# A change to a kernel

A Trainium2 kernel in raw Bass. Each change is traced through the code before it is run; then its result is given, and at the end why.

## The inputs

From the reference program:

~~~python
D_MODEL = 2048
BATCH = 1
SEQ = 256
DEPTH = 1
GLA_HEADS = 4
GLA_KEY_DIM = D_MODEL // 2
GLA_VALUE_DIM = D_MODEL
GLA_HEAD_K = GLA_KEY_DIM // GLA_HEADS
GLA_HEAD_V = GLA_VALUE_DIM // GLA_HEADS
GK_RANK = 16
GATE_LOGIT_NORMALIZER = 16.0
CHUNK = 64
CONV_WIDTH = D_MODEL
CONV_K = 3
FFN_HIDDEN = ((8 * D_MODEL + 3 * 256 - 1) // (3 * 256)) * 256
EPS = 1e-6
IN_SPLITS = [
    GLA_KEY_DIM,
    GLA_KEY_DIM,
    GLA_VALUE_DIM,
    GLA_VALUE_DIM,
    GK_RANK,
    CONV_WIDTH,
    CONV_WIDTH,
    CONV_WIDTH,
    D_MODEL,
    D_MODEL,
]
IN_COLS = int(sum(IN_SPLITS))
SPLIT_IDX = [int(i) for i in np.cumsum(IN_SPLITS)[:-1]]
HYENA_WIDTH = 1024
CONV_WIDTH_2 = 3
FILTER_EMB_DIM = 33
FILTER_HIDDEN = 64
DECAY_TARGET = 1e-2
FAST_DECAY_PCT = 0.3
SLOW_DECAY_PCT = 1.5
DECAY_SHIFT = 0.05
N_HEADS = 8
QK_NOPE_DIM = 128
QK_ROPE_DIM = 64
V_HEAD_DIM = 128
Q_LORA_RANK = 512
KV_LORA_RANK = 256
ROPE_THETA = 10000.0
Q_BLOCK = 128
ATTN_WIDTH = N_HEADS * V_HEAD_DIM
def setup_inputs(seed=0):
    out = dict(first_inputs(seed))
    for name, value in second_inputs(seed + 1).items():
        if name != "x":
            out[name + "_2"] = value
    return out
def setup_inputs(seed=0):
    import zlib
    import numpy as np
    out = dict(_drawn_inputs(seed))
    spreads = {}
    factors = {'b_gk_up': 2.764,
     'gla_norm_w': 5.776,
     'ffn_norm_w': 2.753,
     'hyena_conv_b_2': 2.846,
     'filt_b1_2': 3.19,
     'filt_b2_2': 2.746,
     'ffn_conv_b_2': 4.978}
    for name, (base, spread) in spreads.items():
        noise = np.random.default_rng([zlib.crc32(name.encode()), seed]).standard_normal(out[name].shape)
        drawn = base * np.exp(spread * noise) if base else spread * noise
        out[name] = __import__('jax').numpy.asarray(drawn.astype(out[name].dtype))
    for name, factor in factors.items():
        out[name] = (out[name] * factor).astype(out[name].dtype)
    return out
~~~

## The kernel

This version passes the check below. Parts that the changes do not touch are left out, as marked.

~~~python
from contextlib import ExitStack, contextmanager
import numpy as np
import concourse.bass as bass
from concourse import mybir
F32 = mybir.dt.float32
F32R = mybir.dt.float32r
ALU = mybir.AluOpType
ACT = mybir.ActivationFunctionType
AX = mybir.AxisListType
P = 128
D = 2048
S = 256
# ... lines 13 to 19 left out
RAW = 4
SPLIT = 2
# ... lines 22 to 55 left out
        self.engine, self.sem, self.n, self.run = engine, sem, 0, 0
# ... lines 57 to 68 left out
        self.n, self.run = first + count * per, 0
def k_blocks(u, run=0):
# ... lines 71 to 86 left out
HY = 1024
HT = HY // P
LQ, LKV = 512, 256
QT, KVT = LQ // P, LKV // P
NH = 8
ROPE = 64
QK_SCALE = (P + ROPE) ** -0.5
# ... lines 94 to 98 left out
U_UK = U_UQ + 3
# ... lines 100 to 102 left out
U_FF2 = U_WO2 + DT
COLS = 4
# ... lines 105 to 120 left out
def build_program(nc, d, out):
    ctx = ExitStack()
    with ctx:
        base = -(-nc.sbuf_base // 32) * 32
        def at(name, offset, shape, dt=F32):
            return nc.alloc_sbuf_tensor_at(name, shape, dt, offset=base + offset)
        KB = 1024
        raw = at("raw", 0, [P, RAW, 2048])
        w_hi = at("w_hi", 32 * KB, [P, SPLIT, 2048], F32R)
        w_lo = at("w_lo", 48 * KB, [P, SPLIT, 2048], F32R)
        h = at("h", 64 * KB, [P, DT, S])
        xa = at("xa", 80 * KB, [P, DT, 2 * S], F32R)
# ... lines 133 to 141 left out
        A = misc + 12 * KB
# ... lines 143 to 209 left out
        h_tok = at("h_tok", 64 * KB, [P, COLS, 2, 512])
        x_attn = at("x_attn", A + 32 * KB, [P, HT, 2 * S], F32R)
        x_hyena = at("x_hyena", A, [P, HT, 2 * S], F32R)
        sq_attn = at("sq_attn", B, [P, HT, S])
        sq_hyena = at("sq_hyena", A + 48 * KB, [P, HT, S])
# ... lines 215 to 220 stand in the diff
        ff_end = at("ff_end", A + 68 * KB, [P, 2, 512])
        squares = at("squares", misc + 4 * KB, [P, 512])
        diag = at("diag", misc + 8 * KB, [P, 2, P])
        first_row = at("first_row", A + 44 * KB, [P, D])
# ... lines 225 to 232 left out
        r_mix = at("r_mix", A + 83 * KB, [P, 2])
# ... lines 234 to 240 left out
        aux = ctx.enter_context(nc.psum_tensor("aux", [P, 4, 512], F32))
        def sem(name):
            return ctx.enter_context(nc.semaphore(name))
# ... lines 244 to 251 left out
        raw_loaded = [sem(f"raw_loaded{r}") for r in range(RAW)]
        hi_made = sem("hi_made")
        lo_made = sem("lo_made")
# ... lines 255 to 340 left out
        attn_lo = sem("attn_lo")
# ... lines 342 to 350 left out
        hyena_sum = sem("hyena_sum")
        hyena_root = sem("hyena_root")
        row_loaded = sem("row_loaded")
        half_done = sem("half_done")
        mix_squared = sem("mix_squared")
        mix_mean = sem("mix_mean")
        mix_root = sem("mix_root")
        ff_mean = sem("ff_mean")
# ... lines 359 to 368 stand in the diff
        z_squared = sem("z_squared")
        diag_made = sem("diag_made")
        r_spread = sem("r_spread")
# ... lines 372 to 375 left out
        def column(name, tile):
            return vec[:, bass.ds(VEC[name] + tile, 1)]
        def bank(t):
            return (t + 3) % 4
        def hyena_unit(n):
            u, t = (U_HY + n, T_HY + n) if n < N_HY else (U_HY2 + n - N_HY, T_HY2 + n - N_HY)
            return u, t, n + HT if n < 2 * HT else n - 2 * HT
        LATENTS = ((0, QT), (QT, QT + KVT))
        def next_unit(u, run):
            return isinstance(run, int) and U_FF2 <= u + run < U_FF2 + 2
# ... lines 386 to 396 stand in the diff
            return run + (u - 1)
        block = ctx.enter_context(nc.Block())
        @block.sync
        def _(sp):
            def load_x(g):
                sp.dma_start(h[:, 4 * g:4 * g + 4], d["x"][:, 4 * g:4 * g + 4]).then_inc(x_loaded[g], 16)
            def unit(u, run, src, index, width):
                if u >= RAW:
                    sp.wait_ge(lo_made, made(u - RAW, run))
                sp.dma_start(raw[:, u % RAW, 0:width], src[index][:, 0:width]).then_inc(raw_loaded[u % RAW], 16)
            def load(u0, src, n, width):
                with sp.Fori(0, n // 4) as i:
# ... lines 409 to 411 left out
            sp.dma_start(raw[:, 0, 0:GK_COLS], d["w_gk_low"]).then_inc(raw_loaded[0], 16)
            for g in range(4):
                part_ = slice(512 * g, 512 * (g + 1))
                sp.dma_start(raw[:, 1, part_], d["w_in"][0][:, part_]).then_inc(raw_loaded[1] if g == 3 else first_loaded[g], 16)
# ... lines 416 to 418 left out
            sp.dma_start(ones[:], d["ones"]).then_inc(consts_loaded, 16)
            unit(3, 0, d["w_in"], 2, 2048)
            sp.dma_start(vec[:, DT:NVEC], d["vec"][:, DT:NVEC]).then_inc(vec_loaded, 16)
            sp.dma_start(w_gk[:], d["w_gk_up"]).then_inc(consts_loaded, 16)
            unit(4, 0, d["w_in"], 3, 2048)
            sp.dma_start(reset[:], d["reset"]).then_inc(consts_loaded, 16)
            sp.dma_start(ident[:], d["ident"]).then_inc(consts_loaded, 16)
            sp.dma_start(mask_s[:], d["mask"]).then_inc(consts_loaded, 16)
            load(5, d["w_in"][4:], 124, 2048)
            load(U_WO, d["w_out"], 16, 2048)
            for g in range(GROUPS):
                load(U_FF1 + g * FF_UNITS, d["w_gate_up"][g], 2 * GT, 2048)
                if g == 0:
                    sp.wait_ge(op_lo, 3 * DT)
                    sp.dma_start(first_row[:], d["first_row"]).then_inc(first_row_loaded, 16)
                load(U_FF1 + g * FF_UNITS + 2 * GT, d["w_down"][g], 2 * DT, KD * P)
            sp.wait_ge(op_lo, 2 * DT)
            sp.dma_start(rope[:], d["rope"]).then_inc(tables_loaded, 16)
            sp.dma_start(rot[:], d["rot"]).then_inc(tables_loaded, 16)
# ... lines 438 to 445 left out
            sp.wait_ge(lo_used, U_HY2)
            for buffer, name in ((f_in, "f_in"), (w_f1, "w_f1"), (w_f2, "w_f2"), (f_col, "f_col"), (w_f3, "w_f3")):
                sp.dma_start(buffer[:], d[name]).then_inc(filt_loaded, 16)
            load(U_HY2 + 8, rest[8:], 4, 2048)
            sp.wait_ge(attn_scores, NH)
            sp.dma_start(window[0][:], d["window"][:, 0]).then_inc(win_loaded[0], 16)
            unit(U_HY2 + 12, 0, rest, 12, 2048)
            unit(U_HY2 + 13, 0, rest, 13, 2048)
            sp.wait_ge(attn_read, NH)
            sp.wait_ge(filt_sin, 2)
            sp.dma_start(window[1][:], d["window"][:, 1]).then_inc(win_loaded[1], 16)
            sp.dma_start(dft[:], d["dft"]).then_inc(dft_loaded, 16)
            sp.dma_start(idft[:], d["idft"]).then_inc(dft_loaded, 16)
            for n in range(14, 20):
# ... lines 460 to 469 stand in the diff
                u0 = U_FF2 + g * FF2_UNITS
# ... lines 471 to 478 stand in the diff
                        unit(u0 + 2 * GT + j, 2 * DOWN * i, d["w_down_2"][g], 2 * DOWN * i + j, 1024 if j % DOWN == DOWN - 1 else 2048)
            for n in range(2 * COLS):
                c, g = n // COLS, n % COLS
                sp.wait_ge(fin_made, n + 1)
                sp.dma_start(out[c, :, g * 512:(g + 1) * 512], h_tok[:, g, c]).then_inc(out_stored, 16)
            sp.wait_ge(out_stored, 16 * 2 * COLS)
        @block.scalar
        def _(act):
            step = Steps(act, act_step)
            act.dma_start(vec[:, 0:DT], d["vec"][:, 0:DT]).then_inc(gain_loaded, 16)
            def settle():
                act.sem_inc(act_settled, 1)
            def split(u, run=0):
                if k_blocks(u, run) is None:
                    return
                kt = k_blocks(u, run)
                act.wait_ge(raw_loaded[u % RAW], run * 4 + 16 * (u // RAW + 1))
                if u >= SPLIT:
# ... lines 497 to 503 stand in the diff
                act.wait_ge(acc_free, run + (t + (3 if n == 1 else 4)))
                if n == 1:
                    act.activation(small[:, b % 2], acc[:, b, S:2 * S], ACT.Copy).then_inc(small_made, 1)
                else:
                    act.activation(small[:], acc[:, b:b + 2, S:2 * S], ACT.Copy).then_inc(small_made, 2)
            def prepare(function):
                step.wait()
                step(act.activation(spare[:], column("eps", 0), function))
# ... lines 512 to 515 left out
            step(act.activation(spare[:], spare[:], ACT.Copy))
            act.wait_ge(gain_loaded, 16)
            for g in range(4):
                act.wait_ge(x_loaded[g], 16)
                for m in range(4 * g, 4 * g + 4):
                    act.activation(xa[:, m, 0:S], h[:, m], ACT.Copy, scale=column("mix_norm_w", m)).then_inc(op_hi, 1)
                if g == 0:
                    act.wait_ge(raw_loaded[0], 16)
                    act.activation(w_hi[:, 0, 0:GK_COLS], raw[:, 0, 0:GK_COLS], ACT.Copy).then_inc(hi_made, 1)
                if g < 3:
                    act.wait_ge(first_loaded[g], 16)
                else:
                    act.wait_ge(raw_loaded[1], 16)
                part_ = slice(512 * g, 512 * (g + 1))
                act.activation(w_hi[:, 1, part_], raw[:, 1, part_], ACT.Copy).then_inc(hi_made if g == 3 else first_hi, 1)
# ... lines 531 to 533 left out
            def gates(piece):
# ... lines 535 to 548 left out
                if piece == 12:
                    step.wait()
                    act.activation(e_nb[:], e_nb[:], ACT.Exp, scale=-1.0 / GATE_NORM).then_inc(gate_out, 1)
# ... lines 552 to 560 left out
            act.activation(rstd_t[:], aux[:, 0, 0:S:P], ACT.Copy).then_inc(turned_read, 1)
            with act.Fori(0, HEADS // 2) as i:
                for g in range(2):
# ... lines 564 to 568 left out
                    for c in range(2):
                        act.activation(v_tok[:, bass.ds(2 * i + g, 1), c], acc[:, bank(T_V + 2 * g + c)], ACT.Copy,
                                       scale=rstd_t[:, c:c + 1]).then_inc(small_made, 1)
            def head_part(hd, slot):
# ... lines 573 to 579 left out
                if slot == 6:
                    act.wait_ge(o_scale, hd + 1)
                    act.wait_ge(o_squared, 2 * hd + 2)
                    for c in range(2):
                        act.activation(o_n[:, c], aux[:, c], ACT.Copy, scale=o_rstd[:, c:c + 1]).then_inc(o_read, 1)
# ... lines 585 to 602 left out
            with act.Fori(0, DT // 2) as i:
                for p in range(2):
# ... lines 605 to 612 left out
                    act.activation(xb[:, bass.ds(2 * i + p, 1), 0:S], yb[:, bass.ds(2 * i + p, 1)], ACT.Copy).then_inc(op_hi, 1)
            with act.Fori(0, DT // 4) as i:
                for j in range(4):
# ... lines 616 to 620 left out
                    act.activation(xa[:, bass.ds(4 * i + j, 1), 0:S], tmp[:, 2], ACT.Copy).then_inc(op_hi, 1)
            for g in range(GROUPS):
                u0, t0 = U_FF1 + g * FF_UNITS, T_FF1 + g * FF_TILES
                v0, g0 = 3 * DT + g * GT, 2 * DT + 2 + g * GT
                def gated(run, pairs, ahead=0):
                    for p in range(2):
# ... lines 627 to 636 left out
                        act.activation(hid[:, bass.ds(pairs + p, 1), 0:S], tmp[:, 3], ACT.Copy).then_inc(op_hi, 1)
# ... lines 638 to 679 left out
            def root_of(made_, number, into, mean, done):
                act.wait_ge(made_, number)
                act.activation(into, mean, ACT.Sqrt, bias=column("eps", 0)).then_inc(done, 1)
# ... lines 683 to 695 left out
            def stage_heads(i):
                act.activation(qh[:], q_n[:, 2 * i:2 * i + 2], ACT.Copy).then_inc(head_q, 1)
                act.activation(kh[:], k_n[:, 2 * i:2 * i + 2], ACT.Copy).then_inc(head_q, 1)
            def mixer_part(s):
# ... lines 700 to 702 left out
                if s == 2:
                    for n, (a, b) in enumerate(LATENTS):
                        act.wait_ge(lat_norm, n + 1)
                        act.activation((cq_s if n == 0 else ckv_s)[:, :, 0:S], lat[:, a:b], ACT.Copy).then_inc(lat_hi, 1)
# ... lines 707 to 709 left out
                if 5 <= s < 13:
                    i = (s - 5) // 2
                    for e in range(2):
                        if s % 2:
                            act.wait_ge(attn_peak, 2 * i + (e + 1))
                            for c in range(2):
                                act.activation(prob[:, e, c], aux[:, e, c * S:(c + 1) * S], ACT.Exp, bias=peak[:, e, c:c + 1],
                                               scale=QK_SCALE, accum_out=rows[:, e, c:c + 1]).then_inc(attn_exp, 1)
                        else:
                            act.wait_ge(attn_turned, 2 * i + (e + 1))
                            act.activation(prob_t[:, e], aux[:, 2 - 2 * e], ACT.Copy).then_inc(attn_probt, 1)
# ... lines 721 to 726 left out
                if s in (16, 17):
                    for n in (2 * (s - 16), 2 * (s - 16) + 1):
                        act.wait_ge(k_spec_made, n + 1)
                        act.activation(spec[:, :, n // 2, n % 2 * 512:n % 2 * 512 + 512], aux[:, n % 2 * 2:n % 2 * 2 + 2],
                                       ACT.Copy).then_inc(k_copied, 1)
                if s == 18:
                    for c in range(2):
                        act.wait_ge(u_turned, c + 1)
                        act.activation(u_tok[:, c], aux[:, 2 * c:2 * c + 2], ACT.Copy).then_inc(u_copied, 1)
                if s == 1:
                    for c in range(2):
                        act.activation(h_tok[:, :, c], h_tok[:, :, c], ACT.Copy, scale=r_h[:, c:c + 1]).then_inc(h_scaled, 1)
                if s == 21:
                    act.wait_ge(spec_ready, 4)
                    act.activation(sq_attn[:], q_n[:], ACT.Square, scale=HY ** -0.5).then_inc(attn_squared, 1)
                if s == 22:
                    for k in range(HT):
                        act.activation(x_attn[:, k, 0:S], q_n[:, k], ACT.Copy, scale=column("attn_out_gain", k)).then_inc(attn_hi, 1)
            for n in range(3 * HT):
# ... lines 746 to 749 left out
                if n == N_HY - 1:
# ... lines 751 to 758 left out
                    for u in range(U_UV, U_HY2):
                        split(u + 2)
                        for c in range(2):
                            act.wait_ge(lo_used, u + 1)
                            act.activation(v2[:, c, (u - U_UV) * 512:(u - U_UV + 1) * 512], acc[:, bank(t)], ACT.Copy)\
                               .then_inc(small_made, 2 if t == T_HY2 - 2 else 1)
                            t += 1
            def hyena_high(a, b):
                for k in range(a, b):
                    act.activation(x_hyena[:, k, 0:S], xh[:, 2 * HT + k], ACT.Copy, scale=column("hyena_out_gain", k)).then_inc(hyena_hi, 1)
            def attn_branch(q):
# ... lines 770 to 772 left out
                for c in range(2):
                    act.activation(branch[:, q, c], acc[:, bank(t + c)], ACT.Copy, scale=r_attn[:, c:c + 1]).then_inc(acc_free, 1)
            def mix_square(q, c):
                act.wait_ge(acc_free, T_WO2 + 2 * q + c + 5)
                if q > COLS or c:
                    act.wait_ge(mix_squared, 2 * (q - COLS) + c)
                act.activation(squares[:], branch[:, q - COLS, c], ACT.Square, scale=D ** -0.5,
                               accum_out=s_mix[:, c, q - COLS:q - COLS + 1]).then_inc(mix_squared, 1)
# ... lines 781 to 783 left out
            act.activation(sq_hyena[:], xh[:, 2 * HT:3 * HT], ACT.Square, scale=HY ** -0.5).then_inc(hyena_squared, 1)
            hyena_high(0, 4)
            split(U_WO2 + 3)
            hyena_high(4, HT)
            root_of(attn_sum, 1, r_attn[:], aux[:, 0, 0:2], attn_root)
            attn_branch(0)
            act.sem_inc(small_made, 4 * COLS)
            for q in range(1, COLS):
                split(U_WO2 + 2 * q + 2)
                split(U_WO2 + 2 * q + 3)
# ... lines 794 to 806 stand in the diff
            mix_square(6, 1)
            mix_square(7, 0)
            def z_high(i):
# ... lines 810 to 822 stand in the diff
            split(U_FF2 + 2)
            z_high(6)
            z_high(7)
            for i in range(2 * COLS):
                c, g = i // COLS, i % COLS
# ... lines 828 to 834 stand in the diff
            prepare(ACT.Gelu_apprx_tanh)
            for g in range(GROUPS):
                u0, t0 = U_FF2 + g * FF2_UNITS, T_FF2 + g * FF2_TILES
                v0, g0 = V_FF2 + g * GT, G_FF2 + g * GT
                def gated(run, pairs, ahead=1, last=False):
                    for p in range(2):
# ... lines 841 to 850 left out
                        act.activation(hid[:, bass.ds(pairs + p, 1), 0:S], tmp[:, 3], ACT.Copy).then_inc(op_hi, 1)
# ... lines 852 to 859 left out
                def out_square(c, k):
# ... lines 861 to 863 left out
                    act.activation(squares[:], ff_out[:, c, k], ACT.Square, scale=D ** -0.5,
# ... lines 865 to 867 left out
                for c in range(COLS):
                    for j in range(DOWN):
                        split(u1 + DOWN * c + j + 2)
                    for k in range(2):
                        if g == 0:
                            if k == 0:
                                act.wait_ge(lo_used, u1 + DOWN * (c + 1))
                            act.activation(ff_out[:, c, k], acc[:, bank(t1 + 2 * c + k)], ACT.Copy).then_inc(acc_free, 1)
                            if c == k == 1:
                                act.sem_inc(small_made, 2 * COLS)
# ... lines 878 to 882 left out
        def _(pool):
            def fold(tiles, made, number, order):
                into = tiles[:, 4 * order[0]:4 * order[0] + 4]
                for n, g in enumerate(order[1:]):
                    pool.wait_ge(made, n + 2)
# ... lines 888 to 894 left out
                pool.tensor_tensor(sq[:], h[:, bass.ds(i, 1)], h[:, bass.ds(i, 1)], ALU.mult).then_inc(pool_step, 1)
                pool.wait_ge(pool_step, 2 * i + 2)
                pool.tensor_tensor(ssum[:], ssum[:], sq[:], ALU.add).then_inc(pool_step, 1)
# ... lines 898 to 925 stand in the diff
            def split(u, run=0):
                if k_blocks(u, run) is None:
                    return
                kt = k_blocks(u, run)
                dve.wait_ge(hi_made, made(u, run))
# ... lines 931 to 937 stand in the diff
                    step.wait()
                dve.wait_ge(small_made, run + (t + n))
                if n == 1:
# ... lines 941 to 954 left out
            dve.sem_inc(op_f32, DT)
            dve.wait_ge(gain_loaded, 16)
            for g in range(4):
                for m in range(4 * g, 4 * g + 4):
                    dve.wait_ge(op_hi, m + 1)
                    dve.scalar_tensor_tensor(xa[:, m, S:2 * S], h[:, m], column("mix_norm_w", m), xa[:, m, 0:S],
                                             ALU.mult, ALU.subtract).then_inc(op_lo, 1)
                if g == 0:
                    dve.wait_ge(hi_made, 1)
                    dve.tensor_tensor(w_lo[:, 0, 0:GK_COLS], raw[:, 0, 0:GK_COLS], w_hi[:, 0, 0:GK_COLS], ALU.subtract).then_inc(lo_made, 1)
                if g < 3:
                    dve.wait_ge(first_hi, g + 1)
                else:
                    dve.wait_ge(hi_made, 2)
                part_ = slice(512 * g, 512 * (g + 1))
                dve.tensor_tensor(w_lo[:, 1, part_], raw[:, 1, part_], w_hi[:, 1, part_], ALU.subtract).then_inc(lo_made if g == 3 else first_lo, 1)
# ... lines 971 to 983 left out
            def gates(piece):
# ... lines 985 to 1004 left out
                if piece == 9:
# ... lines 1006 to 1008 left out
                    dve.tensor_tensor(e_end[:].rearrange("p t (n c) -> p (t n) c", c=CH), ends, chunks, ALU.subtract).then_inc(gate_in, 1)
# ... lines 1010 to 1013 left out
            def stage(hd):
# ... lines 1015 to 1027 left out
                dve.sem_inc(staged, 1)
# ... lines 1029 to 1040 left out
            with dve.Fori(0, HEADS // 2) as i:
                for g in range(2):
                    for m in range(4):
                        if m == 3:
                            dve.wait_ge(small_made, 4 * i + (T_V + 2 * g + 2))
                            dve.sem_inc(acc_free, 2)
# ... lines 1047 to 1093 left out
            with step.loop(DT // 2, 6) as i:
                for p in range(2):
# ... lines 1096 to 1109 left out
                    dve.tensor_tensor(xb[:, m, S:2 * S], yb[:, m], xb[:, m, 0:S], ALU.subtract).then_inc(op_lo, 1)
            with step.loop(DT // 4, 0) as i:
                for j in range(4):
# ... lines 1113 to 1116 left out
                    dve.tensor_scalar(tmp[:, 2], h[:, m], column("ffn_norm_w", 4 * i + j), None, ALU.mult).then_inc(op_f32, 1)
# ... lines 1118 to 1311 left out
            def mixer_part(s):
# ... lines 1313 to 1327 left out
                if s == 2:
                    for n, (a, b) in enumerate(LATENTS):
# ... lines 1330 to 1332 left out
                        dve.tensor_tensor(dst[:, :, S:2 * S], lat[:, a:b], dst[:, :, 0:S], ALU.subtract).then_inc(lat_lo, 1)
# ... lines 1334 to 1348 left out
                if s == 16:
                    step.wait()
                    u = xh[:, 2 * HT:3 * HT]
                    dve.tensor_tensor(u, u, xh[:, HT:2 * HT], ALU.mult).then_inc(u_ready, 1)
# ... lines 1353 to 1360 left out
                if s == 22:
                    dve.wait_ge(conv_biased, HT)
                    gated_conv(0, 6)
                if s == 23:
                    for k in range(HT):
                        dve.wait_ge(attn_hi, k + 1)
                        dve.scalar_tensor_tensor(x_attn[:, k, S:2 * S], q_n[:, k], column("attn_out_gain", k), x_attn[:, k, 0:S],
                                                 ALU.mult, ALU.subtract).then_inc(attn_lo, 1)
            for n in range(3 * HT):
# ... lines 1370 to 1375 left out
                step(dve.tensor_scalar(xh[:, k], tmp[:, 2], column("hyena_conv_w", k + 3 * HT), column("hyena_conv_b", k),
                                       ALU.mult, ALU.add))
                step.wait()
                step(dve.scalar_tensor_tensor(xh[:, k, 1:S], tmp[:, 2, 0:S - 1], column("hyena_conv_w", k),
                                              xh[:, k, 1:S], ALU.mult, ALU.add))
                step.wait()
                step(dve.scalar_tensor_tensor(xh[:, k, 0:S - 1], tmp[:, 2, 1:S], column("hyena_conv_w", k + 6 * HT),
# ... lines 1383 to 1392 left out
            def hyena_low(a, b):
                for k in range(a, b):
                    dve.wait_ge(hyena_hi, k + 1)
                    dve.scalar_tensor_tensor(x_hyena[:, k, S:2 * S], xh[:, 2 * HT + k], column("hyena_out_gain", k), x_hyena[:, k, 0:S],
                                             ALU.mult, ALU.subtract).then_inc(hyena_lo, 1)
# ... lines 1398 to 1403 left out
            hyena_low(4, HT)
            folded_squares(sq_hyena, hyena_squared, hyena_folded)
            split(U_WO2 + 4)
            split(U_WO2 + 5)
# ... lines 1408 to 1413 stand in the diff
                t, b = T_WO2 + 2 * q + c, branch[:, q - COLS, c]
                if q == 2 * COLS - 1 and c == 0:
                    dve.wait_ge(half_done, 1)
                else:
                    dve.wait_ge(lo_used, U_WO2 + 2 * q + 2)
                if q == COLS and c == 0:
                    step.wait()
                    dve.wait_ge(acc_free, T_WO2 + 2 * COLS + 4)
                dve.scalar_tensor_tensor(b, acc[:, bank(t)], r_hyena[:, c:c + 1], b, ALU.mult, ALU.add).then_inc(acc_free, 1)
            def branch_gain(q, c):
                g = q - COLS
                dve.wait_ge(row_loaded, 16)
                dve.wait_ge(mix_squared, 2 * g + c + 1)
                step(dve.tensor_tensor(branch[:, g, c], branch[:, g, c], post_row[:, g * 512:(g + 1) * 512], ALU.mult))
            def mix_sum(c):
                dve.wait_ge(mix_squared, 2 * COLS - 1 + c)
                dve.tensor_reduce(r_mix[:, c:c + 1], s_mix[:, c], AX.X, ALU.add).then_inc(mix_mean, 1)
            def mix_rstd(c):
                dve.wait_ge(mix_root, c + 1)
                dve.reciprocal(r_mix[:, c:c + 1], r_mix[:, c:c + 1]).then_inc(mix_rstd_made, 1)
            def residual(i):
                c, g = i // COLS, i % COLS
# ... lines 1436 to 1446 stand in the diff
            dve.wait_ge(h_scaled, 2)
            split(U_WO2 + 10)
            split(U_WO2 + 11)
            hyena_branch(4, 0)
            hyena_branch(4, 1)
            split(U_WO2 + 12)
            branch_gain(4, 0)
            branch_gain(4, 1)
            split(U_WO2 + 13)
            hyena_branch(5, 0)
            hyena_branch(5, 1)
# ... lines 1458 to 1480 stand in the diff
            dve.wait_ge(ff_root, 1)
            step(dve.reciprocal(r_ff[:], r_ff[:]))
            step.wait()
            for c in range(2):
                dve.tensor_scalar(diag[:, c], ident[:], r_ff[:, c:c + 1], None, ALU.mult).then_inc(diag_made, 1)
            split(U_FF2 + 3)
# ... lines 1487 to 1489 left out
            for g in range(GROUPS):
                u0, t0 = U_FF2 + g * FF2_UNITS, T_FF2 + g * FF2_TILES
                v0, g0 = V_FF2 + g * GT, G_FF2 + g * GT
                def gated(run, pairs, ahead=0):
                    for p in range(2):
# ... lines 1495 to 1500 left out
                        step(dve.tensor_scalar(tmp[:, 2], tmp[:, 0], column("ffn_conv_w", k + FT), column("ffn_conv_b", k), ALU.mult, ALU.add))
                        step.wait()
                        step(dve.scalar_tensor_tensor(tmp[:, 2, 1:S], tmp[:, 0, 0:S - 1], column("ffn_conv_w", k), tmp[:, 2, 1:S], ALU.mult, ALU.add))
                        step.wait()
                        dve.scalar_tensor_tensor(tmp[:, 2, 0:S - 1], tmp[:, 0, 1:S], column("ffn_conv_w", k + 2 * FT), tmp[:, 2, 0:S - 1],
# ... lines 1506 to 1511 left out
                        dve.tensor_tensor(hid[:, m, S:2 * S], tmp[:, 3], hid[:, m, 0:S], ALU.subtract).then_inc(op_lo, 1)
# ... lines 1513 to 1527 left out
                def out_gain(c, k):
                    if c == 0 and k == 0:
                        dve.wait_ge(row_loaded, 32)
# ... lines 1531 to 1542 left out
                for c in range(COLS):
# ... lines 1544 to 1547 left out
                    if g and c < COLS - 1:
                        for k in range(2):
                            out_sum(c, k)
                        dve.sem_inc(acc_free, 2)
# ... lines 1552 to 1563 left out
        def _(pe):
            def high(u, run, bnk, x, kt, k0=0, first=True, ready=None):
                pe.wait_ge(hi_made, made(u, run))
# ... lines 1567 to 1572 left out
            def low(u, run, bnk, x, kt, k0=0, final=True):
                pe.wait_ge(lo_made, run + (u + 1))
# ... lines 1575 to 1582 left out
            def first_two(u, t, x, v0, groups):
                for start, end in groups:
                    pe.wait_ge(op_lo, v0 + end)
                    for j in range(2):
                        if start == 0:
                            pe.wait_ge(acc_free, t + j + 1)
                            pe.wait_ge(hi_made, u + j + 1)
# ... lines 1590 to 1594 left out
                        if start == 0:
                            pe.wait_ge(lo_made, u + j + 1)
# ... lines 1597 to 1601 left out
            def by_tokens(u, t, x, k0, n, first, final, tokens=(0, 1), release=True, ready=None, between=None):
                pe.wait_ge(hi_made, made(u, 0))
# ... lines 1604 to 1615 left out
                pe.wait_ge(lo_made, made(u, 0))
# ... lines 1617 to 1624 left out
            def settle():
                pe.sem_inc(pe_settled, 1)
# ... lines 1627 to 1785 left out
            def latent_projections():
                t = T_UQ
                for u in range(U_UQ, U_UV):
                    x, kt = (cq_s, QT) if u < U_UK else (ckv_s, KVT)
                    pe.wait_ge(lat_lo, 1 if u < U_UK else 2)
                    pe.wait_ge(hi_made, u + 1)
# ... lines 1792 to 1797 left out
                    pe.wait_ge(lo_made, u + 1)
# ... lines 1799 to 1805 left out
                for u in range(U_UV, U_HY2):
                    pe.wait_ge(acc_free, t + 2)
                    pe.wait_ge(hi_made, u + 1)
# ... lines 1809 to 1815 left out
                    pe.wait_ge(lo_made, u + 1)
# ... lines 1817 to 1862 left out
            def spectrum(n, inputs, made):
# ... lines 1864 to 1867 left out
                last.then_inc(made, 1)
# ... lines 1869 to 1929 left out
            for n in range(3 * HT):
                u, t, _ = hyena_unit(n)
                mixer_part(n)
                unit(u, 0, t, 0, xa)
# ... lines 1934 to 1940 left out
            for q in range(2 * COLS):
                t = T_WO2 + 2 * q
                pe.wait_ge(acc_free, t + 2)
                x, name = (x_attn, attn_lo) if q < COLS else (x_hyena, hyena_lo)
# ... lines 1945 to 1949 left out
                if q == 0:
                    pe.wait_ge(conv_biased, HT)
                    token_sums(aux[:, 0, 0:2], sq_attn[:, 0], attn_folded, attn_sum)
                if q == 1:
# ... lines 1954 to 1960 stand in the diff
                    last = pe.transpose(aux[:, i % 4, k * P:(k + 1) * P], h_tok[:, g, c, k * P:(k + 1) * P], ident[:])
                last.then_inc(z_turned, 1)
            u, t = U_WO2 + 14, T_WO2 + 14
            by_tokens(u, t, x_hyena, 0, 4, True, False, tokens=(0,), release=False)
            by_tokens(u + 1, t, x_hyena, 4, 4, False, True, tokens=(0,), release=False).then_inc(half_done, 1)
            by_tokens(u, t, x_hyena, 0, 4, True, False, tokens=(1,))
            by_tokens(u + 1, t, x_hyena, 4, 4, False, True, tokens=(1,), between=lambda: turn_z(0))
# ... lines 1968 to 1973 stand in the diff
                    if i == 0:
                        pe.wait_ge(acc_free, T_FF2 + j + 1)
                        pe.wait_ge(hi_made, made(u, 0))
                    for k in range(4 * g, 4 * g + 4):
                        x = xa[:, k].rearrange("p (a s) -> p a s", a=2)[:, :, c * P:(c + 1) * P]
                        last = pe.matmul(dst[:, :, c * P:(c + 1) * P], hi_part(u, 0)[:, k * P:(k + 1) * P], x, start=(i == 0 and k == 0), stop=False)
                    if i == 2 * COLS - 1:
                        last.then_inc(hi_used, 1)
                    if i == COLS:
                        pe.wait_ge(lo_made, made(u, 0))
                    if c:
                        for k in range(4 * g, 4 * g + 4):
                            last = pe.matmul(dst[:, 1], lo_part(u, 0)[:, k * P:(k + 1) * P], xa[:, k, 0:S], start=False, stop=(k == DT - 1))
# ... lines 1987 to 1993 left out
            for g in range(GROUPS):
                u0, t0 = U_FF2 + g * FF2_UNITS, T_FF2 + g * FF2_TILES
                if g == 0:
                    unit(u0 + 2, 0, t0 + 2, 0, xa)
# ... lines 1998 to 2002 left out
                    unit(u0 + 3, 0, t0 + 3, 0, xa)
# ... lines 2004 to 2120 left out
~~~

## The check

Each version is built for the chip and then run in the instruction-level simulator with its race detector on. The run must end, and the outputs must be finite and agree with the reference within bounds. A version can fail by a data race, a semaphore race, a deadlock, NaN or inf, wrong values, a read of memory that it has not written, or a refusal by the build. The simulator fills memory that was never written with NaN and refuses most reads of bytes that still belong to an earlier tile.

## Change 1, to the kernel above

~~~diff
--- before.py
+++ after.py
@@ -215,6 +215,7 @@
         post_row = at("post_row", A + 16 * KB, [P, D])
         next_hi = at("next_hi", A + 24 * KB, [P, 2, 2048], F32R)
         next_lo = at("next_lo", A + 40 * KB, [P, 2, 2048], F32R)
+        ahead_raw = at("ahead_raw", A + 48 * KB, [P, 2048])
         branch = at("branch", A + 60 * KB, [P, COLS, 2, 512])
         ff_out = at("ff_out", A + 44 * KB, [P, COLS, 2, 512])
         last_row = at("last_row", A + 60 * KB, [P, D])
@@ -359,10 +360,11 @@
         ff_root = sem("ff_root")
         out_mean = sem("out_mean")
         out_root = sem("out_root")
-        gain_made = sem("gain_made")
-        pool_scaled = sem("pool_scaled")
+        ahead_loaded = sem("ahead_loaded")
+        ahead_hi = sem("ahead_hi")
+        ahead_lo = sem("ahead_lo")
         mix_rstd_made = sem("mix_rstd_made")
-        z_made = [sem("z_made0"), sem("z_made1")]
+        z_made = sem("z_made")
         z_turned = sem("z_turned")
         z_hi = sem("z_hi")
         z_lo = sem("z_lo")
@@ -386,11 +388,13 @@
         def hi_part(u, run):
             return next_hi[:, u + run - U_FF2] if next_unit(u, run) else w_hi[:, u % SPLIT]
         def lo_part(u, run):
-            return next_lo[:, u + run - U_FF2] if next_unit(u, run) else w_lo[:, u % SPLIT]
+            return next_lo[:, U_FF2 + 1 - (u + run)] if next_unit(u, run) else w_lo[:, u % SPLIT]
         def made(u, run):
             if next_unit(u, run):
                 return u + run
             return U_FF2 + 2 if isinstance(run, int) and u + run == U_FF2 - 1 else run + (u + 1)
+        def splits(u, run):
+            return 2 if isinstance(run, int) and u + run == U_FF2 + 1 else 1
         def consumed(u, run):
             if isinstance(run, int) and U_FF2 <= u + run < U_FF2 + 4:
                 return (U_WO2 + 8, U_WO2 + 8, U_FF2 - 1, U_FF2)[u + run - U_FF2]
@@ -460,10 +464,15 @@
                 unit(U_HY2 + n, 0, rest, n, 2048)
             for n in range(DT):
                 unit(U_WO2 + n, 0, d["w_out_2"], n, 2048)
+                if n == 8:
+                    sp.wait_ge(hyena_sum, 1)
+                    sp.dma_start(ahead_raw[:], d["w_up"][0][0]).then_inc(ahead_loaded, 16)
                 if n == 11:
                     sp.wait_ge(hyena_lo, HT)
                     sp.dma_start(post_row[:], d["post_row"]).then_inc(row_loaded, 16)
-            for u in range(U_FF2, U_FF2 + 4):
+            sp.wait_ge(lo_made, made(U_FF2 - RAW, 0))
+            sp.sem_inc(raw_loaded[U_FF2 % RAW], 16)
+            for u in range(U_FF2 + 1, U_FF2 + 4):
                 unit(u, 0, d["w_up"][0], u - U_FF2, 2048)
             load(U_FF2 + 4, d["w_up"][0][4:], 2 * GT - 4, 2048)
             for g in range(GROUPS):
@@ -471,8 +480,7 @@
                 if g:
                     load(u0, d["w_up"][g], 2 * GT, 2048)
                 else:
-                    sp.wait_ge(z_made[0], 2)
-                    sp.wait_ge(z_made[1], 2 * COLS - 2)
+                    sp.wait_ge(z_made, 2 * COLS)
                     sp.dma_start(last_row[:], d["last_row"]).then_inc(row_loaded, 16)
                 with sp.Fori(0, 2) as i:
                     for j in range(2 * DOWN):
@@ -497,7 +505,7 @@
                     act.wait_ge(hi_used, consumed(u, run))
                     if not next_unit(u, run):
                         act.wait_ge(lo_made, made(u - SPLIT, run))
-                act.activation(hi_part(u, run)[:, 0:kt * P], raw[:, u % RAW, 0:kt * P], ACT.Copy).then_inc(hi_made, 1)
+                act.activation(hi_part(u, run)[:, 0:kt * P], raw[:, u % RAW, 0:kt * P], ACT.Copy).then_inc(hi_made, splits(u, run))
             def mixed(t, run, done, n=1):
                 b = bank(t)
                 act.wait_ge(lo_used, done)
@@ -794,13 +802,16 @@
                 if q == 2:
                     root_of(hyena_sum, 1, r_hyena[:], aux[:, 0, 2:4], hyena_root)
                 attn_branch(q)
+                if q == 2:
+                    act.wait_ge(attn_lo, HT)
+                    act.wait_ge(ahead_loaded, 16)
+                    act.activation(next_hi[:, 0], ahead_raw[:], ACT.Copy).then_inc(ahead_hi, 1)
             for q in range(COLS, 2 * COLS - 2):
                 split(U_WO2 + 2 * q + 2)
                 split(U_WO2 + 2 * q + 3)
                 mix_square(q, 0)
                 mix_square(q, 1)
             split(U_WO2 + 14)
-            split(U_FF2)
             split(U_FF2 + 1)
             split(U_WO2 + 15)
             mix_square(6, 0)
@@ -810,13 +821,12 @@
                 c, g = i // COLS, i % COLS
                 act.wait_ge(z_turned, i + 1)
                 for k in range(4):
-                    last = act.activation(xa[:, 4 * g + k, c * P:(c + 1) * P], aux[:, i % 4, k * P:(k + 1) * P], ACT.Copy,
-                                          scale=column("pre_ffn_gain", 4 * g + k))
-                last.then_inc(z_hi, 1)
+                    act.activation(xa[:, 4 * g + k, c * P:(c + 1) * P], aux[:, i % 4, k * P:(k + 1) * P], ACT.Copy,
+                                   scale=column("pre_ffn_gain", 4 * g + k)).then_inc(z_hi, 1)
             root_of(mix_mean, 1, r_mix[:, 0:1], r_mix[:, 0:1], mix_root)
             z_high(0)
+            mix_square(7, 1)
             z_high(1)
-            mix_square(7, 1)
             root_of(mix_mean, 2, r_mix[:, 1:2], r_mix[:, 1:2], mix_root)
             for i in range(2, 6):
                 z_high(i)
@@ -828,7 +838,7 @@
                 if i:
                     act.wait_ge(z_squared, i)
                 else:
-                    act.wait_ge(z_made[1], 2 * COLS - 2)
+                    act.wait_ge(z_made, 2 * COLS)
                 act.activation(squares[:], h_tok[:, g, c], ACT.Square, scale=D ** -0.5, accum_out=s_ff[:, c, g:g + 1]).then_inc(z_squared, 1)
             root_of(ff_mean, 1, r_ff[:], r_ff[:], ff_root)
             split(U_FF2 + 3)
@@ -898,28 +908,6 @@
             pool.wait_ge(lat_norm, 2)
             pool.memset(k_pad[0][ROPE:P], 0.0).then_inc(pad_cleared, 1)
             pool.memset(k_pad[1][0:ROPE], 0.0).then_inc(pad_cleared, 1)
-            def branch_gain(q, c):
-                g = q - COLS
-                pool.wait_ge(row_loaded, 16)
-                pool.wait_ge(mix_squared, 2 * g + c + 1)
-                pool.tensor_tensor(branch[:, g, c], branch[:, g, c], post_row[:, g * 512:(g + 1) * 512], ALU.mult).then_inc(gain_made, 1)
-            def residual(i):
-                c, g = i // COLS, i % COLS
-                b = branch[:, g, c]
-                pool.wait_ge(mix_rstd_made, c + 1)
-                if g >= 2:
-                    pool.wait_ge(gain_made, (2, 4)[c] if g == 3 else (1, 3)[c])
-                pool.tensor_scalar(b, b, r_mix[:, c:c + 1], None, ALU.mult).then_inc(pool_scaled, 1)
-                pool.wait_ge(pool_scaled, i - 1)
-                pool.tensor_tensor(h_tok[:, g, c], h_tok[:, g, c], b, ALU.add).then_inc(z_made[1], 1)
-            branch_gain(6, 0)
-            branch_gain(7, 0)
-            residual(2)
-            residual(3)
-            branch_gain(6, 1)
-            branch_gain(7, 1)
-            for i in range(4, 8):
-                residual(i)
         @block.vector
         def _(dve):
             step = Steps(dve, dve_step)
@@ -931,7 +919,7 @@
                 if u >= SPLIT:
                     dve.wait_ge(lo_used, consumed(u, run))
                 dve.tensor_tensor(lo_part(u, run)[:, 0:kt * P], raw[:, u % RAW, 0:kt * P],
-                                  hi_part(u, run)[:, 0:kt * P], ALU.subtract).then_inc(lo_made, 1)
+                                  hi_part(u, run)[:, 0:kt * P], ALU.subtract).then_inc(lo_made, splits(u, run))
             def total(t, run, n=1):
                 b = bank(t)
                 if step.n:
@@ -1408,6 +1396,8 @@
             for q in range(2, COLS):
                 split(U_WO2 + 2 * q + 2)
                 split(U_WO2 + 2 * q + 3)
+            dve.wait_ge(ahead_hi, 1)
+            dve.tensor_tensor(next_lo[:, 1], ahead_raw[:], next_hi[:, 0], ALU.subtract).then_inc(ahead_lo, 1)
             dve.wait_ge(hyena_root, 1)
             step(dve.reciprocal(r_hyena[:], r_hyena[:]))
             def hyena_branch(q, c):
@@ -1436,11 +1426,11 @@
                 step.wait()
                 dve.wait_ge(mix_rstd_made, c + 1)
                 dve.scalar_tensor_tensor(h_tok[:, g, c], branch[:, g, c], r_mix[:, c:c + 1], h_tok[:, g, c], ALU.mult, ALU.add)\
-                   .then_inc(z_made[0], 1)
+                   .then_inc(z_made, 1)
             def z_low(i):
                 c, g = i // COLS, i % COLS
-                dve.wait_ge(z_hi, i + 1)
                 for k in range(4):
+                    dve.wait_ge(z_hi, 4 * i + k + 1)
                     dve.scalar_tensor_tensor(xa[:, 4 * g + k, S + c * P:S + (c + 1) * P], aux[:, i % 4, k * P:(k + 1) * P],
                                              column("pre_ffn_gain", 4 * g + k), xa[:, 4 * g + k, c * P:(c + 1) * P],
                                              ALU.mult, ALU.subtract).then_inc(z_lo, 1)
@@ -1458,23 +1448,31 @@
             branch_gain(5, 0)
             branch_gain(5, 1)
             split(U_WO2 + 14)
-            split(U_FF2)
             split(U_FF2 + 1)
             split(U_WO2 + 15)
-            hyena_branch(6, 0)
-            hyena_branch(6, 1)
+            for q, c in ((6, 0), (6, 1)):
+                hyena_branch(q, c)
+            for q, c in ((6, 0), (6, 1)):
+                branch_gain(q, c)
             hyena_branch(7, 0)
             mix_sum(0)
+            branch_gain(7, 0)
             mix_rstd(0)
             residual(0)
             residual(1)
+            residual(2)
             z_low(0)
             hyena_branch(7, 1)
+            residual(3)
+            mix_sum(1)
+            branch_gain(7, 1)
             z_low(1)
-            mix_sum(1)
             mix_rstd(1)
-            for i in range(2, 8):
-                z_low(i)
+            for low, res in ((None, 4), (2, 5), (3, 6), (4, 7), (5, None), (6, None), (7, None)):
+                if low is not None:
+                    z_low(low)
+                if res is not None:
+                    residual(res)
             split(U_FF2 + 2)
             dve.wait_ge(z_squared, 2 * COLS)
             dve.tensor_reduce(r_ff[:], s_ff[:], AX.X, ALU.add).then_inc(ff_mean, 1)
@@ -1954,7 +1952,7 @@
                     token_sums(aux[:, 0, 2:4], sq_hyena[:, 0], hyena_folded, hyena_sum)
             def turn_z(i):
                 c, g = i // COLS, i % COLS
-                pe.wait_ge(z_made[min(i // 2, 1)], i + 1 if i < 2 else i - 1)
+                pe.wait_ge(z_made, i + 1)
                 if i >= 4:
                     pe.wait_ge(z_lo, 4 * (i - 4) + 4)
                 for k in range(4):
@@ -1968,6 +1966,7 @@
             def first_part(i):
                 c, g = i // COLS, i % COLS
                 pe.wait_ge(z_lo, 4 * i + 4)
+                pe.wait_ge(ahead_lo, 1)
                 for j in range(2):
                     u = U_FF2 + j
                     dst = acc[:, bank(T_FF2 + j)].rearrange("p (a s) -> p a s", a=2)
~~~

### Trace

1. The hunks in order.
- `ahead_raw` is placed at A+48 KB, 8 KB per partition.
- Semaphores: `gain_made` and `pool_scaled` go, `ahead_loaded`, `ahead_hi` and `ahead_lo` come, and `z_made` becomes one semaphore.
- `lo_part` swaps the `next_lo` index. `splits` gives 2 for unit U_FF2+1.
- SP loads U_FF2 early into `ahead_raw`, and a bare `sem_inc` replaces its ordinary load. The `last_row` wait becomes `z_made` 8.
- ACT: split increments change, `next_hi[:, 0]` is made at q=2, `split(U_FF2)` goes, `z_hi` counts each k, and `mix_square(7, 1)` moves.
- Pool loses its gains and residuals. DVE makes `next_lo[:, 1]`, takes over that work, and waits on `z_hi` per k.
- PE: `turn_z` waits `z_made` i+1, and `first_part` waits `ahead_lo`.

2. Space and overlap. `next_lo` covers A+40 to A+56 KB, so `next_lo[:, 1]` is A+48 to A+56, exactly `ahead_raw`. `sq_hyena` occupies the same 8 KB. Does the load overwrite squares still wanted? SP waits `hyena_sum` 1, which PE raises after its token sums read `sq_hyena[:, 0]`, and those follow `hyena_folded`. The fold consumed the other tiles. That closes it. `branch` starts at A+60, clear of it.

3. In-place subtraction: `next_lo[:, 1]` = `ahead_raw` - `next_hi[:, 0]`. Input and output are the same addresses at 4 bytes, both step 1. The Trainium skill's VectorE page gives `tensor_tensor` no two-port mode, so the split-half hazard is absent. Every element is read before its own write. Inputs and output are SBUF. Legal.

4. `next_hi[:, 0]` at A+24 to A+32. ACT waits `attn_lo` HT and `ahead_loaded`. The former means DVE has finished reading `q_n`; the latter follows `hyena_sum`, hence the hyena folding. The tenant of A+24 is in left-out lines, so only these orders can be stated. `x_attn` starts at A+32 and `post_row` ends at A+24, so neither overlaps.

5. Swapped low slot. U_FF2+1 now writes `next_lo[:, 0]`, A+40 to A+48, which is `x_attn` tiles 4..7. DVE waits `lo_used` consumed(U_FF2+1) = U_WO2+8, after the last attention unit. U_FF2 uses index U_FF2+1-U_FF2 = 1, where `ahead_lo` wrote. PE reads through `lo_part`, so both names agree.

6. Split counts. After U_WO2+14, `hi_made` and `lo_made` are U_FF2-1. U_FF2+1 adds 2, giving U_FF2+1. U_WO2+15 adds 1, giving U_FF2+2, as `made` expects. `made(U_FF2)` = U_FF2 is met by the double increment, and the early unit is guarded by `ahead_lo`, which follows `ahead_hi`.

7. `raw_loaded[U_FF2 % RAW]`. Unit U_WO2+12 uses this slot. SP waits `lo_made` U_WO2+13 before `sem_inc(..., 16)`, so that unit's wait has already passed. The next user, U_FF2+4, is issued later on SP and its wait needs both amounts. No wait can be met by the wrong increment.

8. Deadlock around the early load. SP at n=8 needs `lo_made` for U_WO2+4, then `hyena_sum`. PE raises that at q=1 from units U_WO2+2 and +3. ACT at q=2 already waits `hyena_sum`, and then `ahead_loaded`. ACT next splits +8 and +9; DVE splits those before waiting `ahead_hi`, which ACT issued earlier. No cycle.

9. Pool work on DVE. `branch_gain(6, 0)` and `(6, 1)` wait `mix_squared` 5 and 6; ACT does those after `hyena_branch` raises `acc_free`. `(7, 0)` waits 7 and `mix_sum(0)` waits 7, before `root_of(mix_mean, 1)`. `(7, 1)` waits 8; ACT makes it after `z_high(0)`. Each gain is a `step`, and `residual` calls `step.wait()`, so it reads finished gains. Residuals run 0,1,2,3,4,5,6,7, so `z_made` i+1 names tile i and ends at 8.

10. The cross-engine chain. PE `turn_z(0)` needs residual 0. ACT `z_high(0)` follows it, then DVE `z_low(0)`, then `hyena_branch(7, 1)`, then ACT `mix_square(7, 1)`, then `mix_sum(1)`. `z_low(1)` needs `z_high(1)`, after that square and `turn_z(1)`, with `z_made` 2 reached. `residual(4)` precedes `z_low(2)`, and residual 7 follows `z_low(4)`. Turn j needs only z_low(j-3) beforehand, so the printed order makes no cycle. PE's exact interleaving with `first_part` is partly left out.

11. `z_hi` per k. ACT for i=0 reads `aux[:, 0, k*P:(k+1)*P]` for k=0..3, now each with `.then_inc(z_hi, 1)`. DVE waits `z_hi, 4 * i + k + 1` and then reads `aux[:, 0, k * P:(k + 1) * P]`. Data for k is ordered: `xa` high is written before `z_hi` reaches k+1. Middle trip i=5, k=2 waits 23, and the last, i=7, k=3, waits 32. Counts are right. What holds DVE's k=0 read away from ACT's k=1 read? Both lie in `aux` bank 0 (512 fp32 is one 2 KiB bank), all four quadrants, on different engines.

12. Before the change `last.then_inc(z_hi, 1)` and a wait of i+1 made DVE begin after all four ACT reads. Now ACT waits for nothing between k=0 and k=1, and DVE is released at k=0's completion. The Trainium skill's PSUM page says ScalarE reads against VectorE reads in one bank and quadrant collide even at disjoint columns, raise `PSUM_COLLISION`, and return wrong data. Nothing printed orders the two. The overlap recurs for each i where DVE is waiting at `z_low`.

13. Bank reuse by PE stays sound. `turn_z(4)` rewrites bank 0 after `z_lo` 4, whose last element followed `z_hi` 4, so both readers are finished. The conflict is confined to ACT and DVE.

14. Weighing. Slots, counts, aliases and dependency chains hold on the printed lines. The fault is the unordered pair of ACT and DVE reads in one `aux` bank, first met at `z_high(0)` with `z_low(0)`. It is expected as a PSUM bank conflict. The remaining doubt is whether the race detector counts read against read; if it does not, no other printed fault stands in the way of a pass.

Verdict before the run: it fails with a data race (chance of passing: 45 in 100).

### Result

The version failed with a data race.

~~~text
PsumBankConflict: PSUM bank conflict (core 0): DVE READ(aux) and the earlier Activation READ(aux) both use PSUM bank 4, partitions 0-31, and nothing orders them: the earlier instruction is Activation instruction #922 and engine DVE is only synchronized with Activation instructions through #919.
Prior Instruction I-2970 : ACT Activation out=[dt.float32r@xa_53_set+1536:[[8192, 128], [1, 128]]] in=[dt.float32@aux_set+384:[[2048, 128], [1, 128]], 0, dt.float32@vec_59_set+269:[[475, 128], [1, 1]], 0] func=ActivationFunctionType.Copy  update:S[z_hi]++1
Current Instruction I-6441 : DVE TensorScalarPtr wait:S[z_hi]>=1 out=[dt.float32r@xa_53_set+256:[[8192, 128], [1, 128]]] in=[dt.float32@aux_set:[[2048, 128], [1, 128]], dt.float32@vec_59_set+266:[[475, 128], [1, 1]], dt.float32r@xa_53_set:[[8192, 128], [1, 128]]] op0=AluOpType.mult reverse0=False op1=AluOpType.subtract reverse1=False apply_transpose=False is_tensor_scalar_addr=False is_scalar_tensor_tensor=True is_tensor_tensor_scan=False negate_second_output=False  update:S[z_lo]++1
~~~

## Trying a fix

Steps 11 and 12 found it: DVE's `z_hi` wait of 1 in `z_low(0)` leaves its `aux` read unordered against ACT #922, offset 384 in bank 4. A repair can count all four ACT reads before DVE's first; the moved wait in `z_low` does so for every tile.

~~~diff
--- before.py
+++ after.py
@@ -1430,6 +1430,6 @@
             def z_low(i):
                 c, g = i // COLS, i % COLS
+                dve.wait_ge(z_hi, 4 * i + 4)
                 for k in range(4):
-                    dve.wait_ge(z_hi, 4 * i + k + 1)
                     dve.scalar_tensor_tensor(xa[:, 4 * g + k, S + c * P:S + (c + 1) * P], aux[:, i % 4, k * P:(k + 1) * P],
                                              column("pre_ffn_gain", 4 * g + k), xa[:, 4 * g + k, c * P:(c + 1) * P],
~~~

The wait for `4 * i + 4` is reached only when ACT has read all four pieces of bank `i % 4`, so the pair is ordered for every tile; the last wait is 32, the final total. `z_high(i)` needs nothing from `z_low(i)`, so no cycle appears, and ACT's later tiles use other banks until `z_lo` frees one. The remaining risk is a fault hidden behind the first, in the early load's aliases or left-out lines. A pass is likely. Chance of passing: 83 in 100.

The patched version passed the check.

The run confirms that waiting for all four copies of a tile closes the conflict; the patched version was not run on a chip. The patch cures the fault. It gives up DVE's start after the first column block, the one overlap that the finer `z_hi` count was made for. The four increments per tile stay, though the moved wait counts them only in fours. The printed code shows no other place to mend.

## Why change 1 failed

The deciding rule is the Trainium skill's PSUM page: ScalarE and VectorE may not access one bank and quadrant at once, reads against reads included. On a chip, by that page, overlapping reads raise `PSUM_COLLISION` and mostly return wrong data. Before the change, the single increment behind the last copy protected these lines, since ScalarE's queue is strict FIFO. This kernel on a chip: not run.

The trace in hindsight. The forecast of a data race was right, and by the real cause. Steps 11 and 12 decided it. They name k=1 as the rival read; the message names k=3, the same fault.

Step 4 on the tenant of A+24 and step 10 on PE's interleaving rested on left-out lines. The result settles step 14's doubt: the checker counts read against read. The patched version keeps the early load and the move of Pool's work to DVE, so these pass the simulator's check.

To carry over. When a semaphore between two engines is made finer-grained over a PSUM tile, check that the earlier release does not let one engine into a bank and quadrant while the other still reads or writes any columns of it; correct data ordering per column is not enough.
